# A change to a kernel

A Trainium2 kernel in Tile. Each change is traced through the code before it is run; then its result is given, and at the end why.

## The inputs

From the reference program:

~~~python
D_MODEL = 1024
BATCH = 1
SEQ = 512
DEPTH = 1
GRID_W = 64
CTX_LEN = 256
N_MIXERS = 4
D_FF = 4 * D_MODEL
N_MOD = 6
EPS = 1e-6
CONV_W = 3
HG_HEAD_DIM = 128
HG_HEADS = D_MODEL // HG_HEAD_DIM
HG_CHUNK = 32
S5_GROUP = 16
S5_GROUPS = D_MODEL // S5_GROUP
S5_STATE = 64
S5_DT_MIN = 1e-3
S5_DT_MAX = 1e-1
NA_HEADS = 16
NA_HEAD_DIM = D_MODEL // NA_HEADS
NA_ROWS = 8
NA_COLS = 16
NA_STRIP = 2 * NA_COLS
DEPTH_2 = 2
N_ATTN_HEADS = 8
HEAD_DIM = D_MODEL // 16
ATTN_DIM = N_ATTN_HEADS * HEAD_DIM
Q_BLOCK = 128
FORGET_BIAS_MEAN = 3.0
POOL_WINDOWS = (2, 4, 8, 16)
N_POOL_GROUPS = len(POOL_WINDOWS)
POOL_GROUP_DIM = D_MODEL // 8
POOL_DIM = N_POOL_GROUPS * POOL_GROUP_DIM
EVEN_IN_DIM = 3 * ATTN_DIM + N_ATTN_HEADS + POOL_DIM
EVEN_MIX_DIM = ATTN_DIM + POOL_DIM
CONV_DIM = D_MODEL
CONV_WIDTH = 31
D_FF_2 = 2816
FFN_CONV_WIDTH = 3
N_EVEN = (DEPTH_2 + 1) // 2
N_ODD = DEPTH_2 // 2
_drawn_inputs = setup_inputs
def setup_inputs(seed=0):
    out = dict(first_inputs(seed))
    for name, value in second_inputs(seed + 1).items():
        if name != "x":
            out[name + "_2"] = value
    return out
def setup_inputs(seed=0):
    import zlib
    import numpy as np
    out = dict(_drawn_inputs(seed))
    spreads = {}
    factors = {'norm_gains': 3.136,
     'even_q_norm_g_2': 6.268,
     'even_k_norm_g_2': 4.957,
     'odd_dw_b_2': 3.386,
     'odd_ln_b_2': 6.951,
     'ffn_conv_b_2': 3.341,
     'odd_norm_g_2': 3.405,
     'odd_ln_g_2': 3.218}
    for name, (base, spread) in spreads.items():
        noise = np.random.default_rng([zlib.crc32(name.encode()), seed]).standard_normal(out[name].shape)
        drawn = base * np.exp(spread * noise) if base else spread * noise
        out[name] = jnp.asarray(drawn.astype(out[name].dtype))
    for name, factor in factors.items():
        out[name] = (out[name] * factor).astype(out[name].dtype)
    return out
~~~

## The kernel

This version passes the check below. Parts that the changes do not touch are left out, as marked.

~~~python
import math
from contextlib import ExitStack
import concourse.bass as bass
import concourse.tile as tile
from concourse import mybir
from concourse._compat import with_exitstack
F32 = mybir.dt.float32
F32R = mybir.dt.float32r
I32 = mybir.dt.int32
AF = mybir.ActivationFunctionType
ALU = mybir.AluOpType
AX = mybir.AxisListType
P = 128
D = 1024
T = 512
KB = D // P
NT = T // P
EPS = 1e-6
NH = 8
DH = 64
DA = DH + 2
POOL_W = (2, 4, 8, 16)
FF = 2816
FB = FF // P
CW = 31
PAD = CW - 1
NLEAD = 7
N_STAGE = 3
N_SPLIT = 6
MASKED = -3.0e38
_COLS = [
# ... lines 32 to 37 left out
_OFF = {}
# ... lines 39 to 42 left out
NPAR = _n
SC_ORDER = [(KB * g + i) for i in range(KB) for g in (1, 2, 0)]
THIRDS = ((0, 11), (11, 22), (22, 32))
HALVES = ((0, 11), (11, 22))
def ksplit(k0, k1):
    n = -(-(k1 - k0) // 8)
    step = -(-(k1 - k0) // n)
    return [(k, min(k + step, k1)) for k in range(k0, k1, step)]
class Stream:
    def __init__(self, nc, pool, chunks, n_stage, n_split):
        self.nc, self.pool, self.chunks = nc, pool, chunks
        self.n_stage, self.n_split = n_stage, n_split
        self.staged, self.parts = {}, {}
        self.n_dma = self.n_cut = self.used = 0
        self.late = []
    def load(self, n):
        while self.n_dma < min(n, len(self.chunks)):
            ap = self.chunks[self.n_dma]
            w = ap.shape[-1]
            t = self.pool.tile([P, 1024], F32, tag="stage", name="stage", bufs=self.n_stage)
            self.nc.sync.dma_start(out=t[:, :w], in_=ap)
            self.staged[self.n_dma] = (t, w)
            self.n_dma += 1
    def cut(self, n, late=False):
        nc = self.nc
        while self.n_cut < min(n, len(self.chunks)):
            self.load(self.n_cut + 1)
            t, w = self.staged.pop(self.n_cut)
            hi = self.pool.tile([P, 1024], F32R, tag="whi", name="whi", bufs=self.n_split)
            lo = self.pool.tile([P, 1024], F32R, tag="wlo", name="wlo", bufs=self.n_split)
# ... lines 73 to 76 left out
        if not late:
            self.finish()
    def finish(self):
        for lo, t, hi in self.late:
            self.nc.vector.tensor_sub(lo, t, hi)
        self.late = []
        self.load(self.n_cut + self.n_stage)
    def take(self):
        self.cut(self.used + 1)
        p = self.parts.pop(self.used)
        self.used += 1
        return p
    def ahead(self, lag=1, late=False):
        self.cut(self.used + self.n_split - lag, late)
@with_exitstack
def fused(ctx: ExitStack, tc: tile.TileContext, a, out: bass.AP):
    nc = tc.nc
    V, S, PE, G = nc.vector, nc.scalar, nc.tensor, nc.gpsimd
    ctx.enter_context(tc.manual_schedule())
    const = ctx.enter_context(tc.tile_pool(name="const", bufs=1))
    xp = ctx.enter_context(tc.tile_pool(name="xp", bufs=1))
    yp = ctx.enter_context(tc.tile_pool(name="yp", bufs=8))
    xa = ctx.enter_context(tc.tile_pool(name="xa", bufs=16))
    wsp = ctx.enter_context(tc.tile_pool(name="wsp", bufs=1))
    wk = ctx.enter_context(tc.tile_pool(name="wk", bufs=7))
    small = ctx.enter_context(tc.tile_pool(name="small", bufs=2))
    psum = ctx.enter_context(tc.tile_pool(name="psum", bufs=8, space=bass.MemoryType.PSUM))
    def bank(name="ps"):
        return psum.tile([P, T], F32, tag="ps", name=name)
    def work(name="wk"):
        return wk.tile([P, T], F32, tag="wk", name=name)
# ... lines 108 to 114 left out
    def plan_mlp(w_in, w_out, parts, per, extra):
        n_in, total = 0, parts[-1][1]
        for k0, k1 in parts:
            upto = min(k1 + extra, total)
            for n in range(n_in * per, upto * per):
                chunks.append(w_in[n])
            n_in = max(n_in, upto)
            for n in range(KB):
                for p0, p1 in ksplit(k0, k1):
                    chunks.append(w_out[n][:, p0 * P:p1 * P])
# ... lines 125 to 142 left out
    W = Stream(nc, wsp, chunks, N_STAGE, N_SPLIT)
    cs = const.tile([P, KB], F32, name="cs")
    nc.sync.dma_start(out=cs, in_=a["c"])
    st = ExitStack()
    adap = st.enter_context(tc.tile_pool(name="adap", bufs=2))
    st1 = ExitStack()
    adap1 = st1.enter_context(tc.tile_pool(name="adap1", bufs=2))
    ada1 = {}
    N_ADA1 = 4
    def load_ada1(b):
        if b < KB:
            t = adap1.tile([P, 2, KB, P], F32, tag="ada1", name="ada1", bufs=N_ADA1)
            nc.sync.dma_start(out=t.rearrange("p m k c -> p (m k c)"), in_=a["ada1"][b])
            ada1[b] = t
    x = []
    for b in range(KB):
        t = xp.tile([P, T], F32, name=f"x{b}")
        nc.sync.dma_start(out=t, in_=a["x"][b])
        x.append(t)
    par = const.tile([P, NPAR], F32, name="par")
    for b in range(N_ADA1):
# ... lines 164 to 166 left out
        W.load(min(b + 1, N_STAGE))
    def col(name, j=0, n=1):
        o = _OFF[name] + j
        return par[:, o:o + n]
    ones = const.tile([P, P], F32, name="ones")
    V.memset(ones, 1.0)
    ident = const.tile([P, P], F32, name="ident")
    G.affine_select(out=ident, in_=ones, pattern=[[1, P]], base=0, channel_multiplier=-1,
                    compare_op=ALU.is_equal, fill=0.0)
    upper = const.tile([P, P], F32, name="upper")
    G.affine_select(out=upper, in_=ones, pattern=[[1, P]], base=0, channel_multiplier=-1,
                    compare_op=ALU.is_ge, fill=0.0)
    mask_f = const.tile([P, P], F32, name="mask_f")
    V.memset(mask_f, 0.0)
    G.affine_select(out=mask_f, in_=mask_f, pattern=[[-1, P]], base=0, channel_multiplier=1,
                    compare_op=ALU.is_ge, fill=MASKED)
    identr = const.tile([P, P], F32R, name="identr")
    V.tensor_copy(identr, ident)
    def rsqrt(src, n, scale, name, late=None, eps=True):
        v = src
        if eps:
            v = small.tile([P, 64], F32, tag="rv", name="rv")[:, :n]
            V.tensor_scalar(v, src, scale, EPS, op0=ALU.mult, op1=ALU.add)
        y = small.tile([P, 64], F32, tag=f"ry{name}", name="ry")[:, :n]
        V.tensor_scalar(y.bitcast(I32), v.bitcast(I32), 1, None, op0=ALU.logical_shift_right)
        hv = small.tile([P, 64], F32, tag="rh", name="rh")[:, :n]
        V.tensor_scalar(hv, v, -9.0 / 128.0, None, op0=ALU.mult)
        V.tensor_scalar(y.bitcast(I32), y.bitcast(I32), -1.0, float(0x5F3759DF), op0=ALU.mult, op1=ALU.add)
        t = small.tile([P, 64], F32, tag="rt", name="rt")[:, :n]
# ... lines 196 to 198 left out
        V.scalar_tensor_tensor(y, t, 5.0, y, op0=ALU.add, op1=ALU.mult)
        V.tensor_mul(t, y, y)
        V.tensor_scalar(y, y, 0.375, None, op0=ALU.mult)
# ... lines 202 to 204 left out
        V.scalar_tensor_tensor(y, t, 1.5, y, op0=ALU.add, op1=ALU.mult)
        return y
    class Sums:
        def __init__(self, slot):
            self.slot, self.acc, self.last = slot, None, None
        def _next(self):
            if self.acc is None:
                self.acc = wk.tile([P, T], F32, tag=f"acc{self.slot}", name="acc", bufs=1)
                return self.acc, False
            return work("term"), True
        def _add(self, t, last):
            if last:
                self.last = t
            else:
                V.tensor_add(self.acc, self.acc, t)
        def square(self, src, scale=1.0, later=False, last=False):
            t, more = self._next()
            S.activation(t, src, AF.Square, scale=scale)
            def end():
                if more:
                    self._add(t, last)
            return end if later else end()
        def product(self, u, g, w, last=False):
            t, more = self._next()
            V.scalar_tensor_tensor(t, u, g, w, op0=ALU.mult, op1=ALU.mult)
            if more:
                self._add(t, last)
        def plain(self, src, last=False):
            if self.acc is None:
                t, _ = self._next()
                S.copy(t, src)
            else:
                self._add(src, last)
    class Total:
        def __init__(self, m):
            self.m, self.ps = m, bank("ps_ss")
        def _products(self, t, o):
            for j in range(NT):
                PE.matmul(self.ps[:, o + j:o + j + 1], t[:, j * P:(j + 1) * P], ones[:, 0:1], start=True, stop=True)
        def begin(self):
            self._products(self.m.acc, 0)
            return self
        def copy(self):
            self.t = small.tile([P, NT], F32, tag="tot", name="tot", bufs=6)
            V.tensor_copy(self.t, self.ps[:, :NT])
            return self
        def last(self):
            self._products(self.m.last, NT)
            return self
        def end(self):
            V.tensor_add(self.t, self.t, self.ps[:, NT:2 * NT])
            return self.t
    def total(m):
        return Total(m).begin().copy().t
    def first_norm(tots, late=None):
        for t in tots:
            t.last()
        return rsqrt(tots[0].end(), NT, 1.0 / D, "n", late)
    def mean_eps(sxx):
        t = small.tile([P, NT], F32, tag="sxx", name="sxx")
        V.tensor_scalar(t, sxx, 1.0 / D, EPS, op0=ALU.mult, op1=ALU.add)
        return t
    def second_norm(r, tots, sxx):
        sxy, syy = tots[1].t, tots[2].t
        v = small.tile([P, NT], F32, tag="tn", name="tn")
        V.tensor_mul(v, r, syy)
        V.scalar_tensor_tensor(v, sxy, 2.0, v, op0=ALU.mult, op1=ALU.add)
        V.tensor_mul(v, v, r)
        V.scalar_tensor_tensor(v, v, 1.0 / D, sxx, op0=ALU.mult, op1=ALU.add)
        return rsqrt(v, NT, 1.0, "m", eps=False)
    def turned(r):
        ps = bank("ps_bc")
        for j in range(NT):
            PE.transpose(ps[:, j * P:(j + 1) * P], r[:, j:j + 1].to_broadcast([P, P]), ident)
        return ps
    def kept(ps):
        t = wk.tile([P, T], F32, tag="rbc", name="rbc", bufs=2)
        S.copy(t, ps)
        return t
    def spread(r):
        return kept(turned(r))
    def warm(n, src):
        ps = bank("ps_w")
        for _ in range(n):
            PE.matmul(ps, identr, src[0], start=True, stop=True)
    def part_pair(name, pool=None, tag="xa"):
        pool = pool or xa
        return (pool.tile([P, T], F32R, tag=tag, name=name + "h"), pool.tile([P, T], F32R, tag=tag, name=name + "l"))
    def cut_value(dst, src):
        S.copy(dst[0], src)
        V.tensor_sub(dst[1], src, dst[0].bitcast(F32))
    def cut_scaled(dst, src, g, p=P):
        S.activation(dst[0][:p], src, AF.Copy, scale=g)
        V.scalar_tensor_tensor(dst[1][:p], src, g, dst[0][:p].bitcast(F32), op0=ALU.mult, op1=ALU.subtract)
    def prod3(ps, w, o, act, first, last):
        hi, lo = w[0][:, o:o + P], w[1][:, o:o + P]
        PE.matmul(ps, hi, act[0], start=first, stop=False)
        PE.matmul(ps, hi, act[1], start=False, stop=False)
        PE.matmul(ps, lo, act[0], start=False, stop=last)
    def in_block(acts, between=None):
        w, ps = W.take(), bank()
        for k in range(KB):
            if between and k == KB - 1:
                between()
            prod3(ps, w, k * P, acts[k], k == 0, k == KB - 1)
        return ps
    def lead_blocks(acts_of, n):
# ... lines 312 to 325 left out
        return pss
    def out_block(acts, k0, k1, between=None):
        ps = bank()
        for p0, p1 in ksplit(k0, k1):
            w = W.take()
            for k in range(p0, p1):
                if between and k == k1 - 1:
                    between()
                prod3(ps, w, (k - p0) * P, acts[k], k == k0, k == k1 - 1)
        return ps
    mod = const.tile([P, 48], F32, name="mod")
    S.activation(cs, cs, AF.Silu)
    N_DVE = 4
    scale1 = const.tile([P, KB], F32, name="scale1")
    ah, mod_acc, mod_ps = {}, {}, {}
    def mod1_rows(b):
        if b >= KB:
            return
        t = ada1[b]
        acc = adap1.tile([P, 2, P], F32, tag="adacc0", name="adacc1", bufs=3)
        V.tensor_scalar(acc, t[:, :, 0, :], cs[:, 0:1], None, op0=ALU.mult)
        for k in range(1, N_DVE):
            V.scalar_tensor_tensor(acc, t[:, :, k, :], cs[:, k:k + 1], acc, op0=ALU.mult, op1=ALU.add)
        mod_acc.setdefault(b, []).append(acc)
    def mod1_rows2(b):
        if b >= KB:
            return
        t = ada1[b]
        acc = adap1.tile([P, 2, P], F32, tag="adacc1", name="adacc1", bufs=3)
        S.activation(acc, t[:, :, N_DVE, :], AF.Copy, scale=cs[:, N_DVE:N_DVE + 1])
        for k in range(N_DVE + 1, KB):
            pr = adap1.tile([P, 2, P], F32, tag="adapr", name="adapr", bufs=3)
            S.activation(pr, t[:, :, k, :], AF.Copy, scale=cs[:, k:k + 1])
            G.tensor_add(acc, acc, pr)
        mod_acc.setdefault(b, []).append(acc)
    def mod1_sum(b):
        ps = bank("ps_mod")
        for m in range(2):
            for i, acc in enumerate(mod_acc[b]):
                PE.matmul(ps[:, m:m + 1], acc[:, m, :], ones[:, 0:1], start=(i == 0), stop=(i == 1))
        del mod_acc[b], ada1[b]
        mod_ps[b] = ps
    def mod1_end(b):
        ps = mod_ps.pop(b)
        for m in range(2):
            V.tensor_add(mod[:, m * KB + b:m * KB + b + 1], ps[:, m:m + 1], col("ada_b", m * KB + b))
        V.scalar_tensor_tensor(scale1[:, b:b + 1], mod[:, KB + b:KB + b + 1], 1.0, col("g_pre", b),
                               op0=ALU.add, op1=ALU.mult)
        W.load(b + N_ADA1)
        load_ada1(b + N_ADA1)
    def normed(src, rbc):
        t = work("mt")
        V.tensor_mul(t, src, rbc)
        return t
    def modulated(t, sc, sh, b):
        av = work("mv")
        S.activation(av, t, AF.Identity, bias=sh, scale=sc)
        dst = part_pair(f"a{b}")
        S.copy(dst[0], av)
        return dst, av
    def modulated_first(t, sc, sh, b):
        dst = part_pair(f"a{b}")
        S.activation(dst[0], t, AF.Identity, bias=sh, scale=sc)
        av = work("mv")
        S.activation(av, t, AF.Identity, bias=sh, scale=sc)
        return dst, av
    def second_part(pair, v):
        V.tensor_sub(pair[1], v, pair[0].bitcast(F32))
        return pair
    def mod1(b):
        t = normed(x[b], rb)
        mod1_end(b)
        return modulated(t, scale1[:, b:b + 1], mod[:, b:b + 1], b)
# ... lines 399 to 403 left out
    sxx = total(nx)
    rb = spread(rsqrt(sxx, NT, 1.0 / D, "n"))
    sxx = mean_eps(sxx)
    mod1_sum(0)
# ... lines 408 to 410 left out
    for b in range(1, 3):
        mod1_rows(b)
        mod1_rows2(b)
    pss = [bank() for _ in range(NLEAD)]
    for b in range(KB):
        w = W.take()
        for n in range(NLEAD):
            prod3(pss[n], w, n * P, ah[b], b == 0, b == KB - 1)
            if b == 0 and n == 1:
                mod1_sum(1)
                m = mod1(1)
                W.cut(2)
                ah[1] = second_part(*m)
            if n == 4 and b + 2 < KB:
                mod1_sum(b + 2)
        if b + 2 < KB:
# ... lines 427 to 430 left out
            ah[b + 2] = second_part(*m)
        else:
            W.cut(W.used + 3)
    st1.close()
    st_u = ExitStack()
    ua = st_u.enter_context(tc.tile_pool(name="ua", bufs=16))
    ada2 = {}
    N_ADA2 = 32
    def load_ada2(i):
        if i < N_ADA2:
            t = adap.tile([P, 2, T], F32, tag="ada2", name="ada2", bufs=2)
            nc.sync.dma_start(out=t.rearrange("p k c -> p (k c)"), in_=a["ada2"][i])
            ada2[i] = t
    adacc = {}
    ada_next = [0]
    def step_ada2():
# ... lines 447 to 450 left out
        g, q = divmod(i, 4)
        t = ada2.pop(i)
        if q == 0:
            adacc[g] = adap.tile([P, T], F32, tag="adacc2", name="adacc2", bufs=2)
        acc = adacc[g]
        for kk in range(2):
            k = 2 * q + kk
            if k == 0:
                V.tensor_scalar(acc, t[:, 0, :], cs[:, 0:1], None, op0=ALU.mult)
            else:
                V.scalar_tensor_tensor(acc, t[:, kk, :], cs[:, k:k + 1], acc, op0=ALU.mult, op1=ALU.add)
        load_ada2(i + 2)
        if q == 3:
            full.append((g, blocks[0]))
    full, blocks = [], [0]
    def end_ada2(wait=2):
        blocks[0] += 1
        while full and blocks[0] >= full[0][1] + wait:
            g = full.pop(0)[0]
            acc = adacc.pop(g)
            ps = bank("ps_mod2")
            for j in range(4):
                PE.matmul(ps[:, j:j + 1], acc[:, j * P:(j + 1) * P], ones[:, 0:1], start=True, stop=True)
            o = 2 * KB + 4 * g
            V.tensor_add(mod[:, o:o + 4], ps[:, :4], col("ada_b", o, 4))
    for i in range(2):
        load_ada2(i)
    W.load(W.n_cut + 2)
    u1 = {}
    def conv3(i, pc, pv, pb):
        c_sb = work("c_sb")
        S.copy(c_sb, pc)
        cv = work("cv")
        V.tensor_mul(cv, pv, c_sb)
        o = work("cvo")
        S.activation(o, cv, AF.Copy, scale=col("sc_conv", KB + i))
        V.scalar_tensor_tensor(o[:, 1:], cv[:, :T - 1], col("sc_conv", i), o[:, 1:], op0=ALU.mult, op1=ALU.add)
        V.scalar_tensor_tensor(o[:, :T - 1], cv[:, 1:], col("sc_conv", 2 * KB + i), o[:, :T - 1],
                               op0=ALU.mult, op1=ALU.add)
        V.tensor_mul(o, o, pb)
        u1[i] = part_pair(f"u{i}", ua, "ua")
        cut_value(u1[i], o)
    conv3(0, *pss[0:3])
    conv3(1, *pss[3:6])
    todo = list(pss[6:])
    acts = [ah[k] for k in range(KB)]
    i = 2
    for n in range(len(SC_ORDER) - NLEAD):
        todo.append(in_block(acts))
        end_ada2()
        if len(todo) == 3:
            conv3(i, *todo)
            todo, i = [], i + 1
        W.ahead()
        for _ in range(2 if n % 4 == 3 else 1):
            step_ada2()
    gate1 = const.tile([P, KB], F32, name="gate1")
# ... lines 508 to 511 left out
    def y_sums(b, gate, src):
        g, last = gate[:, b:b + 1], b == KB - 1
        ny.square(src, last=last)
        nxy.product(src, g, x[b], last=last)
        nyy.square(src, g, last=last)
    def begin_totals():
        tots.extend(Total(n).begin() for n in (ny, nxy, nyy))
        for t in tots:
            t.copy()
    for b in range(KB):
        ps = in_block(acts, begin_totals if b == KB - 1 else None)
        if b < KB - 1:
            end_ada2(2 if b < KB - 2 else 0)
        if b == 0:
            V.tensor_mul(gate1, mod[:, 2 * KB:3 * KB], col("g_post", 0, KB))
        y[b] = yp.tile([P, 8 * DA], F32, tag="y", name="y")
        if b < KB - 1:
            W.ahead(1 if b < KB - 2 else 0)
        y_sums(b, gate1, ps)
        S.copy(y[b][:, :T], ps)
        if ada_next[0] < 24:
            step_ada2()
        if b == KB - 2:
            scale2 = const.tile([P, KB], F32, name="scale2")
            V.scalar_tensor_tensor(scale2, mod[:, 4 * KB:5 * KB], 1.0, col("g_pre_ff", 0, KB),
                                   op0=ALU.add, op1=ALU.mult)
    def ends():
        for t in tots[1:]:
            t.end()
    warm(6, u1[0])
    r1 = first_norm(tots, ends)
    rb = turned(r1)
    warm(9, u1[0])
    rb2 = turned(second_norm(r1, tots, sxx))
    warm(10, u1[0])
    st_u.close()
    def residual(b, gate, rb):
        t = normed(y[b][:, :T], rb)
        V.scalar_tensor_tensor(x[b], t, gate[:, b:b + 1], x[b], op0=ALU.mult, op1=ALU.add)
    hp = st.enter_context(tc.tile_pool(name="hp", bufs=24))
    hid = {}
    def relu2(n, ps):
        r = work("r")
        S.activation(r, ps, AF.Relu)
        sq = work("r2")
        V.tensor_mul(sq, r, r)
        hid[n] = part_pair(f"h{n}", hp, "hp")
        cut_value(hid[n], sq)
    ah, cur = {}, {}
    def mod2_a(k):
        if k < KB:
            residual(k, gate1, rb)
    def mod2_b(k):
        if k < KB:
            f = modulated if k else modulated_first
            cur[k] = f(normed(x[k], rb2), scale2[:, k:k + 1], mod[:, 3 * KB + k:3 * KB + k + 1], k)
    def mod2_c(k):
        mod2_a(k + 1)
        ah[k] = second_part(*cur.pop(k))
        mod2_b(k + 1)
        return ah[k]
    lead = 5
    mod2_a(0)
    mod2_b(0)
    for n, ps in enumerate(lead_blocks(mod2_c, lead)):
        relu2(n, ps)
        W.ahead(lead - 1 - n)
    acts = [ah[k] for k in range(KB)]
    n_in = lead
    y = {}
    nx, ny, nxy, nyy = Sums(3), Sums(0), Sums(1), Sums(2)
    gate2 = const.tile([P, KB], F32, name="gate2")
    for part, (k0, k1) in enumerate(THIRDS):
        upto = min(k1 + 1, THIRDS[-1][1])
        while n_in < upto:
            relu2(n_in, in_block(acts))
            W.ahead()
            n_in += 1
            end_ada2()
            step_ada2()
        if part == 1:
            V.tensor_mul(gate2, mod[:, 5 * KB:6 * KB], col("g_post_ff", 0, KB))
            for b in range(KB):
                nx.square(x[b])
        tots = []
        for b in range(KB):
            end = part == len(THIRDS) - 1 and b == KB - 1
            ps = out_block(hid, k0, k1, begin_totals if end else None)
            if part == 0:
                y[b] = yp.tile([P, 8 * DA], F32, tag="y", name="y")
                S.copy(y[b][:, :T], ps)
            else:
                V.tensor_add(y[b][:, :T], y[b][:, :T], ps)
            if part == 2 and b == 1:
                sx = mean_eps(total(nx))
            last = part == len(THIRDS) - 1
            if not end:
                W.ahead()
            if last:
                y_sums(b, gate2, y[b][:, :T])
    warm(6, hid[31])
    r1 = first_norm(tots)
    rb_ps = turned(r1)
    rb = kept(rb_ps)
    ends()
    warm(7, hid[31])
    st.close()
    xs = {}
    def to_even_a(b):
        if b < KB:
            residual(b, gate2, rb if b else rb_ps)
            xs[b] = part_pair(f"e{b}")
            S.activation(xs[b][0], x[b], AF.Copy, scale=col("g_even", b))
    def to_even(b):
        to_even_a(b + 1)
        V.scalar_tensor_tensor(xs[b][1], x[b], col("g_even", b), xs[b][0].bitcast(F32), op0=ALU.mult, op1=ALU.subtract)
    st = ExitStack()
    at = st.enter_context(tc.tile_pool(name="at", bufs=1))
    def tok_prod(pss, w, kk, k):
        for tt in range(NT):
            s = slice(tt * P, (tt + 1) * P)
            hi, lo = w[0][:, kk * T:(kk + 1) * T], w[1][:, kk * T:(kk + 1) * T]
            PE.matmul(pss[tt], xs[k][0][:, s], hi, start=(k == 0), stop=False)
            PE.matmul(pss[tt], xs[k][0][:, s], lo, start=False, stop=False)
            PE.matmul(pss[tt], xs[k][1][:, s], hi, start=False, stop=(k == KB - 1))
    pss = [bank() for _ in range(2 * NT)]
    to_even_a(0)
    for q in range(4):
# ... lines 640 to 644 left out
        if q == 2:
            maskr = at.tile([P, P], F32R, name="maskr")
            V.tensor_copy(maskr, mask_f)
            wf = at.tile([P, KB * NH], F32, name="wf")
            nc.sync.dma_start(out=wf, in_=a["w_f"])
            wfh = at.tile([P, KB * NH], F32R, name="wfh")
            wfl = at.tile([P, KB * NH], F32R, name="wfl")
            S.copy(wfh, wf)
            V.tensor_sub(wfl, wf, wfh.bitcast(F32))
        if q == 1:
            rtok = second_norm(r1, tots, sx)
        W.ahead(2)
    qk, ssqk = [], at.tile([P, 2 * NT * NH], F32, name="ssqk")
    for i, ps in enumerate(pss):
        t = yp.tile([P, NH, DA], F32, tag="y", name="qk")
        src = ps.rearrange("p (h d) -> p h d", h=NH)
        S.copy(t[:, :, :DH], src)
        sq = work("qsq").rearrange("p (h d) -> p h d", h=NH)
        S.activation(sq, src, AF.Square)
        V.tensor_reduce(ssqk[:, i * NH:(i + 1) * NH], sq, axis=AX.X, op=ALU.add)
        qk.append(t)
    qt, kt = qk[:NT], qk[NT:]
    pf = bank("ps_f")
    for k in range(KB):
        c = slice(k * NH, (k + 1) * NH)
        PE.matmul(pf[:NH], wfh[:, c], xs[k][0], start=(k == 0), stop=False)
        PE.matmul(pf[:NH], wfh[:, c], xs[k][1], start=False, stop=False)
        PE.matmul(pf[:NH], wfl[:, c], xs[k][0], start=False, stop=(k == KB - 1))
    fr = work("fr")
    S.copy(fr[:NH], pf[:NH])
    def gates():
        ps = bank("ps_ft")
        for tt in range(NT):
            PE.transpose(ps[:, tt * NH:(tt + 1) * NH], fr[:NH, tt * P:(tt + 1) * P], ident[:NH, :NH])
        fl = at.tile([P, NT * NH], F32, name="fl")
        for tt in range(NT):
            s = slice(tt * NH, (tt + 1) * NH)
            V.scalar_tensor_tensor(fl[:, s], ps[:, s], rtok[:, tt:tt + 1], col("bf", 0, NH), op0=ALU.mult, op1=ALU.add)
        fe = at.tile([P, NT * NH], F32, name="fe")
        S.activation(fe, fl, AF.Abs)
        S.activation(fe, fe, AF.Exp, scale=-1.0)
        S.activation(fe, fe, AF.Ln, bias=1.0)
        V.scalar_tensor_tensor(fl, fl, 0.0, fe, op0=ALU.min, op1=ALU.subtract)
        return fl
    def by_token(t, n):
        return t.unsqueeze(2).to_broadcast([P, NT, n])
    rr = at.tile([P, NT], F32, name="rr")
# ... lines 692 to 696 left out
    for i in range(2):
        s = rqk[:, i * NT * NH:(i + 1) * NT * NH].rearrange("p (t h) -> p t h", h=NH)
        V.tensor_mul(s, s, by_token(rtok, NH))
    V.tensor_scalar(rqk[:, :NT * NH], rqk[:, :NT * NH], 1.0 / math.sqrt(DH), None, op0=ALU.mult)
    for i, t in enumerate(qk):
        r = rqk[:, i * NH:(i + 1) * NH].unsqueeze(2).to_broadcast([P, NH, DH])
        V.tensor_mul(t[:, :, :DH], t[:, :, :DH], r)
    def heads_pair(c):
        return tuple(at.tile([P, T], F32R, tag=f"ma{c}{p}", name="ma") for p in "hl")
    rb = spread(rtok)
    mix = {}
    acts = [xs[k] for k in range(KB)]
    mixed = {}
    for g, w in reversed(list(enumerate(POOL_W))):
        ps = in_block(acts)
        u = work("u")
        V.tensor_mul(u, ps, rb)
        W.ahead()
        if g == 3:
            fl = gates()
        s = u
        step = 1
        while step < w:
            s2 = work("us")
            V.tensor_add(s2[:, step:], s[:, step:], s[:, :T - step])
            V.tensor_copy(s2[:, :step], s[:, :step])
            s, step = s2, 2 * step
        m = work("um")
        V.scalar_tensor_tensor(m, s, 1.0 / w, u, op0=ALU.mult, op1=ALU.subtract)
        V.tensor_mul(m[:, :16], s[:, :16], col("inv", 16 * g, 16))
        V.tensor_sub(m[:, :16], m[:, :16], u[:, :16])
        mixed[g] = heads_pair(g)
        cut_value(mixed[g], m)
    def sum_gates():
        pc = bank("ps_c")
        for tt in range(NT):
            o = pc[:, tt * NH:(tt + 1) * NH]
            for i in range(tt):
                PE.matmul(o, ones, fl[:, i * NH:(i + 1) * NH], start=(i == 0), stop=False)
            PE.matmul(o, upper, fl[:, tt * NH:(tt + 1) * NH], start=(tt == 0), stop=True)
        for tt in range(NT):
            c = pc[:, tt * NH:(tt + 1) * NH].unsqueeze(2)
            V.tensor_copy(qt[tt][:, :, DH:DH + 1], c)
            G.memset(qt[tt][:, :, DH + 1:DA], 1.0)
            G.memset(kt[tt][:, :, DH:DH + 1], 1.0)
            V.tensor_scalar(kt[tt][:, :, DH + 1:DA], c, -1.0, None, op0=ALU.mult)
    QT = {}
    def prep(h):
# ... lines 745 to 747 left out
        if h == 0:
            place = [at.tile([P, NT, T], F32R, tag=t, name=t) for t in ("pth", "ptl")]
        for n, (ts_, g, nm) in enumerate(((qt, "qg", "q"), (kt, "kg", "k"))):
            ps = bank("ps_t")
            for tt in range(NT):
                PE.transpose(ps[:DA, tt * P:(tt + 1) * P], ts_[tt][:, h, :], ident)
            dst = part_pair(nm) if h else tuple(t[:, n, :] for t in place)
            cut_scaled(dst, ps[:DA, :], col(g)[:DA], DA)
            r.append(dst)
        QT[h] = r
    pv = [bank() for _ in range(NT)]
    for q in range(4):
        w = W.take()
        for kk in range(2):
            tok_prod(pv, w, kk, 2 * q + kk)
        if q == 2:
            sum_gates()
            prep(0)
        W.ahead(1 if q < 3 else 0)
    vs = []
    def cut_values():
        for tt in range(NT):
            v = (at.tile([P, T], F32R, name=f"vh{tt}"), at.tile([P, T], F32R, name=f"vl{tt}"))
            cut_scaled(v, pv[tt], rtok[:, tt:tt + 1])
            vs.append(v)
    prob = {}
    AT = {0: (0, 3 * P), 1: (1, 0), 2: (0, 0), 3: (2, 0)}
    def tri(name):
        b = [bank(name) for _ in range(3)]
        return [b[AT[i][0]][:, AT[i][1]:AT[i][1] + (i + 1) * P] for i in range(NT)]
    def scores(h):
        (qh, ql), (kh, kl) = QT.pop(h)
        pss = tri("ps_s")
        nm = small.tile([P, NT], F32, tag="nm", name="nm")
        for i in range(NT):
            n = (i + 1) * P
            s = slice(i * P, n)
            ps = pss[i]
            PE.matmul(ps, qh[:DA, s], kh[:DA, :n], start=True, stop=False)
            PE.matmul(ps, qh[:DA, s], kl[:DA, :n], start=False, stop=False)
            PE.matmul(ps, ql[:DA, s], kh[:DA, :n], start=False, stop=False)
            PE.matmul(ps[:, s], identr, maskr, start=False, stop=True)
        for i, ps in enumerate(pss):
            V.tensor_reduce(nm[:, i:i + 1], ps, axis=AX.X, op=ALU.max, negate=True)
        prob[h] = (pss, nm)
    def exps(h):
        pss, nm = prob[h]
        l = small.tile([P, NT], F32, tag="l", name="l")
        ts = []
        for i in range(NT):
            p = at.tile([P, (i + 1) * P], F32, tag=f"p{i}", name="p", bufs=2)
            S.activation(p, pss[i], AF.Exp, bias=nm[:, i:i + 1], accum_out=l[:, i:i + 1])
            ts.append(p)
        V.reciprocal(l, l)
        prob[h] = (ts, l)
    def shares(h):
        ts, l = prob[h]
        for i, p in enumerate(ts):
            S.activation(p, p, AF.Copy, scale=l[:, i:i + 1])
        prob[h] = ts
    PT = {}
    def turn(h):
        if h < 0:
            return
        th, tl = [at.tile([P, NT, T], F32R, tag=t, name=t) for t in ("pth", "ptl")]
        pss = tri("ps_p")
        for i, p in enumerate(prob.pop(h)):
            for j in range(i + 1):
                PE.transpose(pss[i][:, j * P:(j + 1) * P], p[:, j * P:(j + 1) * P], ident)
        for i in range(NT):
            src = pss[i].rearrange("p (j q) -> p j q", q=P)
            dh, dl = th[:, :i + 1, i * P:(i + 1) * P], tl[:, :i + 1, i * P:(i + 1) * P]
            S.copy(dh, src)
            V.tensor_sub(dl, src, dh.bitcast(F32))
        PT[h] = (th, tl)
    mixa = {}
    def values(h):
        if h < 0:
            return
        th, tl = PT.pop(h)
        ps = bank("ps_o")
        c, r = h // 2, h % 2
        cc = slice(c * P, (c + 1) * P)
# ... lines 831 to 838 left out
        rows = slice(r * DH, (r + 1) * DH)
        dh, dl = mixa[c][0][rows], mixa[c][1][rows]
        S.copy(dh, ps[rows])
        V.tensor_sub(dl, ps[rows], dh.bitcast(F32))
    def pool_out():
        w = W.take()
        for g in reversed(range(4)):
            ps = bank("ps_y")
            prod3(ps, w, g * P, mixed[g], True, True)
            mix[4 + g] = part_pair(f"mp{g}")
            cut_scaled(mix[4 + g], ps, col("pool_scale", g))
        W.ahead()
    def half_out(b):
        if b % 2 == 0:
            half_out.w = W.take()
        ps = bank()
        for k in range(4):
            prod3(ps, half_out.w, ((b % 2) * 4 + k) * P, mix[4 + k], k == 0, k == 3)
        V.tensor_add(x[b], x[b], ps)
        if b % 2 == 1:
            W.ahead()
    for h in range(NH):
        scores(h)
# ... lines 862 to 866 left out
        if h == 0:
            pool_out()
        else:
            half_out(h - 1)
        shares(h)
        values(h - 1)
    nxt = {"n": Sums(0), "x": {}}
    def residual_next(b, ps, gain):
        V.tensor_add(x[b], x[b], ps)
        n = nxt["x"][b] = part_pair(f"n{b}")
        g = col(gain, b)
        S.activation(n[0], x[b], AF.Copy, scale=g)
        square = nxt["n"].square(x[b], later=True)
        finish_next()
        def end():
            V.scalar_tensor_tensor(n[1], x[b], g, n[0].bitcast(F32), op0=ALU.mult, op1=ALU.subtract)
            square()
        nxt["end"] = end
    def finish_next():
        end = nxt.pop("end", None)
        if end:
            end()
    turn(NH - 1)
    half_out(KB - 1)
    ws = [W.take(), W.take()]
    lead = [bank() for _ in range(4)]
    def att_out(b, ps, k, w):
        prod3(ps, w, ((b % 2) * 4 + k) * P, mixa[k], k == 0, k == 3)
# ... lines 895 to 898 left out
    for b in range(KB):
        if b < 4:
            ps = lead[b]
            att_out(b, ps, 3, ws[b // 2])
        else:
            if b % 2 == 0:
                w = W.take()
            ps = bank()
            for k in range(4):
                att_out(b, ps, k, w)
        if b % 2 == 1 and b > 1:
            W.ahead(0, True)
        residual_next(b, ps, "g_ffn0")
        if b == KB - 1:
            finish_next()
        W.finish()
    st.close()
    def ffn(l, next_gain):
        nonlocal nxt
        st = ExitStack()
        hp = st.enter_context(tc.tile_pool(name=f"hp{l}", bufs=24))
# ... lines 920 to 923 left out
        hid = {}
        def pair(n, pg, pv, rb):
            both = []
            for ps, j in ((pg, n), (pv, FB + n)):
                z = work("z")
                V.tensor_mul(z, ps, rb)
                o = work("zo")
                S.activation(o, z, AF.Identity, bias=col(fcb, j), scale=col(fcw, 2 * 2 * FB + j))
                both.append((z, o, j))
            for s in (1, 2):
                for z, o, j in both:
                    V.scalar_tensor_tensor(o[:, s:], z[:, :T - s], col(fcw, (2 - s) * 2 * FB + j), o[:, s:],
                                           op0=ALU.mult, op1=ALU.add)
            g, v = both[0][1], both[1][1]
            S.activation(g, g, AF.Silu)
            V.tensor_mul(v, v, g)
            hid[n] = part_pair(f"f{n}", hp, "hp")
            cut_value(hid[n], v)
        n_in = 0
        for part, (k0, k1) in enumerate(HALVES):
            upto = min(k1 + 1, FB)
            if n_in == 0:
                def act_of(k):
                    nonlocal rb
                    if k == 1:
                        W.ahead(4)
                    elif k == KB - 1:
                        rb = rsqrt(total(norm), NT, 1.0 / D, "n")
                    return acts[k]
                rb = None
                ps = lead_blocks(act_of, 4)
                rb = spread(rb)
                pair(0, ps[0], ps[1], rb)
                W.ahead(2)
                pair(1, ps[2], ps[3], rb)
                W.ahead(0)
                n_in = 2
            while n_in < upto:
                pg, pv = in_block(acts), in_block(acts)
                pair(n_in, pg, pv, rb)
                W.ahead()
                n_in += 1
            for b in range(KB):
                ps = out_block(hid, k0, k1)
                if part == 0:
                    V.tensor_add(x[b], x[b], ps)
                elif next_gain:
                    residual_next(b, ps, next_gain)
                    if b == KB - 1:
                        finish_next()
                else:
                    V.tensor_add(x[b], x[b], ps)
                    nc.sync.dma_start(out=out[b], in_=x[b])
                W.ahead()
        st.close()
    ffn(0, "g_odd")
    st = ExitStack()
    cp = st.enter_context(tc.tile_pool(name="cp", bufs=2))
    acts = [nxt["x"][k] for k in range(KB)]
    norm = nxt["n"]
    nxt = {"n": Sums(0), "x": {}}
    N_DIAG = 14
    n_pe = [14] * 7 + [28]
    whi = cp.tile([P, CW * KB], F32R, name="dwh", bufs=1)
    wlo = cp.tile([P, CW * KB], F32R, name="dwl", bufs=1)
    S.copy(whi, col("dw_w", 0, CW * KB))
    V.tensor_sub(wlo, col("dw_w", 0, CW * KB), whi.bitcast(F32))
    wh32, wl32 = whi.bitcast(F32), wlo.bitcast(F32)
    mean = const.tile([P, P], F32, name="mean")
    V.memset(mean, -1.0 / P)
    touch = small.tile([P, 1], F32, tag="touch", name="touch")
    V.memset(touch, 0.0)
    pivot = cp.tile([P, T], F32R, name="pivot", bufs=1)
    n1, n2 = Sums(1), Sums(2)
    cu = {}
    def glu(i, pa, pg, rb):
        t = work("gt")
        V.tensor_mul(t, pg, rb)
        S.activation(t, t, AF.Sigmoid)
        va = work("ga")
        V.tensor_mul(va, pa, rb)
        u = cp.tile([P, PAD + T], F32, tag="cu", name="cu")
        G.memset(u[:, :PAD], 0.0)
        V.tensor_mul(u[:, PAD:], va, t)
        uh = cp.tile([P, PAD + T], F32R, tag="cuh", name="cuh")
        ul = cp.tile([P, PAD + T], F32R, tag="cul", name="cul")
        S.copy(uh, u)
        V.tensor_sub(ul, u, uh.bitcast(F32))
        cu[i] = (u, uh, ul)
    y = {}
    def diagonal(j):
        dh = cp.tile([P, P], F32R, tag="dh", name="dh", bufs=N_DIAG)
        dl = cp.tile([P, P], F32R, tag="dl", name="dl", bufs=N_DIAG)
        S.activation(dh, ident, AF.Copy, scale=wh32[:, j:j + 1])
        S.activation(dl, ident, AF.Copy, scale=wl32[:, j:j + 1])
        return dh, dl
    ps_dw, early = {}, {}
    def prepare(i):
        early[i] = [diagonal(i * CW + k) for k in range(min(N_DIAG, n_pe[i]))]
    def taps(i, between=None):
        _, uh, ul = cu[i]
        ps = ps_dw[i] = bank("ps_dw")
        n, res = n_pe[i], None
        for k in range(n):
            if between and k == n - 6:
                res = between()
            dh, dl = early[i][k] if k < N_DIAG else diagonal(i * CW + k)
            s = slice(k, k + T)
            PE.matmul(ps, dh, uh[:, s], start=(k == 0), stop=False)
            PE.matmul(ps, dh, ul[:, s], start=False, stop=False)
            PE.matmul(ps, dl, uh[:, s], start=False, stop=(i == 0 and k == n - 1))
        if i > 0:
            PE.matmul(ps, identr, pivot, start=False, stop=True)
        return res
    def dwconv(i):
        u, ps, n = cu.pop(i)[0], ps_dw.pop(i), n_pe[i]
        o = yp.tile([P, 8 * DA], F32, tag="y", name="y")[:, :T]
        def tap(k):
            return u[:, k:k + T], col("dw_w", i * CW + k)
        o2 = work("o2")
        u_n, w_n = tap(n)
        V.tensor_scalar(o2, u_n, w_n, col("dw_b", i), op0=ALU.mult, op1=ALU.add)
        V.scalar_tensor_tensor(o2, *tap(n + 1), o2, op0=ALU.mult, op1=ALU.add)
        if i == KB - 1:
            for k in range(n + 2, CW):
                V.scalar_tensor_tensor(o2, *tap(k), o2, op0=ALU.mult, op1=ALU.add)
            V.tensor_add(o, o2, ps)
        else:
            for m, k in enumerate(range(n + 2, CW)):
                t = o2 if m % 2 else o
                V.scalar_tensor_tensor(t, *tap(k), t if m else ps, op0=ALU.mult, op1=ALU.add)
            V.tensor_add(o, o, o2)
        y[i] = o
        if i > 0:
            ln_sums(i)
    def ln_sums(i):
        last = i == KB - 1
        n1.plain(y[i], last=last)
        n2.square(y[i], last=last)
    def make_pivot():
        ps = bank("ps_mu")
        PE.matmul(ps, mean, y[0], start=True, stop=True)
        S.copy(pivot, ps)
        V.tensor_add(y[0], y[0], pivot.bitcast(F32))
        ln_sums(0)
    rb = None
    for i in range(KB):
        pa = in_block(acts)
        if rb is None:
            r = rsqrt(total(norm), NT, 1.0 / D, "n")
        pg = in_block(acts)
        if rb is None:
            rb = spread(r)
        glu(i, pa, pg, rb)
        W.ahead()
        if i == 2:
            make_pivot()
        if i > 0:
            taps(i - 1)
        prepare(i)
        if i > 0:
            dwconv(i - 1)
    def begin_sums():
        return [Total(n).begin().copy() for n in (n1, n2)]
    sums = taps(KB - 1, begin_sums)
    S.activation(touch, touch, AF.Silu)
    dwconv(KB - 1)
    warm(8, acts[0])
    s1, s2 = [n.last().end() for n in sums]
    nm = small.tile([P, NT], F32, tag="lm", name="lm")
    V.tensor_scalar(nm, s1, -1.0 / D, None, op0=ALU.mult)
    sq = small.tile([P, NT], F32, tag="lq", name="lq")
    V.tensor_scalar(sq, s2, 1.0 / D, EPS, op0=ALU.mult, op1=ALU.add)
    var = small.tile([P, NT], F32, tag="lv", name="lv")
    V.tensor_mul(var, nm, nm)
    V.scalar_tensor_tensor(var, var, -1.0, sq, op0=ALU.mult, op1=ALU.add)
    r = rsqrt(var, NT, 1.0, "n", eps=False)
    warm(8, acts[0])
    rb = turned(r)
    V.tensor_mul(nm, nm, r)
    nb = turned(nm)
    warm(8, acts[0])
    sl = {}
    st.close()
    slp = st.enter_context(tc.tile_pool(name="slp", bufs=16))
    cur = {}
    def ln_a(i):
        if i < KB:
            t = work("lt")
            V.tensor_mul(t, y[i], rb)
            V.tensor_add(t, t, nb)
            sl[i] = part_pair(f"s{i}", slp, "sl")
            if i == 0:
                S.activation(sl[i][0], t, AF.Silu, bias=col("ln_b", i), scale=col("ln_g", i))
            S.activation(t, t, AF.Silu, bias=col("ln_b", i), scale=col("ln_g", i))
            if i > 0:
                S.copy(sl[i][0], t)
            cur[i] = t
    def ln_b(i):
        ln_a(i + 1)
        return second_part(sl[i], cur.pop(i))
    lead = 4
    ln_a(0)
    pss = lead_blocks(ln_b, lead)
    acts = [sl[k] for k in range(KB)]
    for b in range(KB):
        ps = pss[b] if b < lead else in_block(acts)
        W.ahead(max(lead - 1 - b, 0), True)
        residual_next(b, ps, "g_ffn1")
        if b == KB - 1:
            finish_next()
        W.finish()
    st.close()
    ffn(1, None)
def _blocks(w):
    k, n = w.shape
    return w.reshape(k // P, P, n // P, P).transpose(2, 1, 0, 3).reshape(n // P, P, k)
def _columns(v):
    return v.reshape(-1, P).T
def _layout(np, i):
# ... lines 1144 to 1152 left out
    r["ada1"] = ada[:, :, :2].transpose(3, 1, 2, 0, 4).reshape(KB, P, 2 * KB * P)
    rest = f["ada_w"][0][:, 2 * D:].reshape(4, 2, P, 8, T)
    r["ada2"] = rest.transpose(3, 0, 2, 1, 4).reshape(32, P, 2 * T)
    r["mlp_in"] = _blocks(f["mlp_w_in"][0])
    r["mlp_out"] = _blocks(f["mlp_w_out"][0])
    w = f["even_w_in_2"][0]
    for n, name in enumerate(("w_q", "w_k", "w_v")):
        s = w[:, n * T:(n + 1) * T].reshape(4, 2, P, T)
        r[name] = s.transpose(0, 2, 1, 3).reshape(4, P, 2 * T)
# ... lines 1162 to 1175 left out
    inv = np.zeros((4, 16), np.float32)
    for g, w in enumerate(POOL_W):
        inv[g] = 1.0 / np.minimum(np.arange(1, 17), w)
    cols = {
# ... lines 1180 to 1182 left out
        "g_ffn1": _columns(f["ffn_norm_g_2"][1]), "pool_scale": _columns(f["even_pool_scale_2"][0]),
        "dw_w": f["odd_dw_w_2"][0].reshape(CW, KB, P).transpose(2, 1, 0).reshape(P, KB * CW),
        "dw_b": _columns(f["odd_dw_b_2"][0]), "ln_g": _columns(f["odd_ln_g_2"][0]), "ln_b": _columns(f["odd_ln_b_2"][0]),
        "bf": np.broadcast_to(f["even_b_f_2"][0][None], (P, NH)),
        "inv": np.broadcast_to(inv.reshape(1, 64), (P, 64)),
    }
    for n, name in enumerate(("g_pre", "g_post", "g_pre_ff", "g_post_ff")):
        cols[name] = _columns(f["norm_gains"][0, n])
    for name, src in (("qg", "even_q_norm_g_2"), ("kg", "even_k_norm_g_2")):
        g = f[src][0]
        cols[name] = np.concatenate([g, one, np.zeros(P - DA, np.float32)])[:, None]
    for l in range(2):
        cols[f"fcw{l}"] = _columns(f["ffn_conv_w_2"][l])
# ... lines 1196 to 1198 left out
def kernel(**inputs):
# ... lines 1200 to 1207 left out
    for name, v in laid.items():
        arrays[f"in_{name}"] = v
        args[name] = nc.dram_tensor(f"in_{name}", v.shape, _mybir.dt.from_np(v.dtype), kind="ExternalInput").ap()
    out = nc.dram_tensor("out_0", (KB, P, T), F32, kind="ExternalOutput").ap()
# ... lines 1212 to 1217 left out
~~~

## The check

Each version is built for the chip and then run in the instruction-level simulator with its race detector on. The run must end, and the outputs must be finite and agree with the reference within bounds. A version can fail by a data race, a semaphore race, a deadlock, NaN or inf, wrong values, a read of memory that it has not written, or a refusal by the build. The simulator fills memory that was never written with NaN and refuses most reads of bytes that still belong to an earlier tile. Tile gives a tile its slot at its first write; tiles of one tag take their slots in the order in which the code first writes them, while other ready work may be reordered; a deadlock over slots is found when the kernel is built. The race detector takes semaphore waits and drains, with what follows from them, as order. Queue order serves between TensorE's matmuls and transposes, except in the row-tile case below; on another engine it does not order a compute instruction's write after an earlier compute instruction's read, whatever the distance. It also counts as data races, when nothing orders them, two engines on one PSUM bank and 32-partition quadrant, reads included; two matmuls from different row tiles of one tiling mode into one bank and quadrant; and two Pool instructions in which different Q7 cores both read or both write the same 16 partitions, the cores being counted from each operand's start partition. A wait on an engine's compute instruction covers its earlier compute instructions. Most reads of SBUF or PSUM bytes last written under another tensor's name are refused, padding included.

## Change 1, to the kernel above

~~~diff
--- before.py
+++ after.py
@@ -982,8 +982,8 @@
     acts = [nxt["x"][k] for k in range(KB)]
     norm = nxt["n"]
     nxt = {"n": Sums(0), "x": {}}
-    N_DIAG = 14
-    n_pe = [14] * 7 + [28]
+    N_DIAG = 10
+    n_pe, n_pool = [11]+[9]*4+[11,13,20], [8]*7+[6]
     whi = cp.tile([P, CW * KB], F32R, name="dwh", bufs=1)
     wlo = cp.tile([P, CW * KB], F32R, name="dwl", bufs=1)
     S.copy(whi, col("dw_w", 0, CW * KB))
@@ -996,20 +996,36 @@
     pivot = cp.tile([P, T], F32R, name="pivot", bufs=1)
     n1, n2 = Sums(1), Sums(2)
     cu = {}
+    def tap(i, k):
+        return cu[i][0][:, k:k + T], col("dw_w", i * CW + k)
+    po, o2s = {}, {}
+    def pool_first(i):
+        po[i] = cp.tile([P, T], F32, tag="po", name="po")
+        return po[i]
+    def pool_tap(i, k):
+        u, w = tap(i, k)
+        pr = cp.tile([P, T], F32, tag="pr", name="pr", bufs=3)
+        S.activation(pr, u, AF.Copy, scale=w)
+        G.tensor_add(po[i], po[i], pr)
     def glu(i, pa, pg, rb):
-        t = work("gt")
-        V.tensor_mul(t, pg, rb)
-        S.activation(t, t, AF.Sigmoid)
+        V.tensor_mul(pg, pg, rb)
+        S.activation(pg, pg, AF.Sigmoid)
         va = work("ga")
         V.tensor_mul(va, pa, rb)
-        u = cp.tile([P, PAD + T], F32, tag="cu", name="cu")
+        u = cp.tile([P, PAD + T], F32, tag="cu", name="cu", bufs=3)
         G.memset(u[:, :PAD], 0.0)
-        V.tensor_mul(u[:, PAD:], va, t)
+        V.tensor_mul(u[:, PAD:], va, pg)
+        W.ahead(1, True)
         uh = cp.tile([P, PAD + T], F32R, tag="cuh", name="cuh")
         ul = cp.tile([P, PAD + T], F32R, tag="cul", name="cul")
         S.copy(uh, u)
+        W.finish()
         V.tensor_sub(ul, u, uh.bitcast(F32))
         cu[i] = (u, uh, ul)
+        u, w = tap(i, n_pe[i] + n_pool[i])
+        o2s[i] = bank("o2")
+        S.activation(o2s[i], u, AF.Copy, scale=w)
+        G.tensor_scalar(pool_first(i), *tap(i, n_pe[i]), col("dw_b", i), op0=ALU.mult, op1=ALU.add)
     y = {}
     def diagonal(j):
         dh = cp.tile([P, P], F32R, tag="dh", name="dh", bufs=N_DIAG)
@@ -1019,41 +1035,44 @@
         return dh, dl
     ps_dw, early = {}, {}
     def prepare(i):
-        early[i] = [diagonal(i * CW + k) for k in range(min(N_DIAG, n_pe[i]))]
-    def taps(i, between=None):
+        diags = early.setdefault(i, [])
+        k, n = n_pe[i] + 1, n_pe[i] + n_pool[i]
+        for j in range(max(min(N_DIAG, n_pe[i]), n - k)):
+            if len(diags) < min(N_DIAG, n_pe[i]):
+                diags.append(diagonal(i * CW + len(diags)))
+            if k + j < n:
+                pool_tap(i, k + j)
+    def taps(i, k0=0, k1=CW, between=None):
         _, uh, ul = cu[i]
-        ps = ps_dw[i] = bank("ps_dw")
-        n, res = n_pe[i], None
-        for k in range(n):
-            if between and k == n - 6:
+        if k0 == 0:
+            ps_dw[i] = bank("ps_dw")
+        ps, n, res = ps_dw[i], n_pe[i], None
+        for k in range(k0, min(k1, n)):
+            if between and k == k0 + 1:
                 res = between()
             dh, dl = early[i][k] if k < N_DIAG else diagonal(i * CW + k)
             s = slice(k, k + T)
             PE.matmul(ps, dh, uh[:, s], start=(k == 0), stop=False)
             PE.matmul(ps, dh, ul[:, s], start=False, stop=False)
-            PE.matmul(ps, dl, uh[:, s], start=False, stop=(i == 0 and k == n - 1))
-        if i > 0:
+            PE.matmul(ps, dl, uh[:, s], start=False, stop=(i < 2 and k == n - 1))
+        if i > 1 and k1 >= n:
             PE.matmul(ps, identr, pivot, start=False, stop=True)
         return res
     def dwconv(i):
-        u, ps, n = cu.pop(i)[0], ps_dw.pop(i), n_pe[i]
+        ps, n = ps_dw.pop(i), n_pe[i] + n_pool[i]
         o = yp.tile([P, 8 * DA], F32, tag="y", name="y")[:, :T]
-        def tap(k):
-            return u[:, k:k + T], col("dw_w", i * CW + k)
-        o2 = work("o2")
-        u_n, w_n = tap(n)
-        V.tensor_scalar(o2, u_n, w_n, col("dw_b", i), op0=ALU.mult, op1=ALU.add)
-        V.scalar_tensor_tensor(o2, *tap(n + 1), o2, op0=ALU.mult, op1=ALU.add)
-        if i == KB - 1:
-            for k in range(n + 2, CW):
-                V.scalar_tensor_tensor(o2, *tap(k), o2, op0=ALU.mult, op1=ALU.add)
-            V.tensor_add(o, o2, ps)
-        else:
-            for m, k in enumerate(range(n + 2, CW)):
-                t = o2 if m % 2 else o
-                V.scalar_tensor_tensor(t, *tap(k), t if m else ps, op0=ALU.mult, op1=ALU.add)
-            V.tensor_add(o, o, o2)
+        o2 = o2s.pop(i)
+        rest = list(range(n + 1, CW))
+        for m, k in enumerate(rest[:-1]):
+            t = ps if m % 2 and i < KB - 1 else o2
+            V.scalar_tensor_tensor(t, *tap(i, k), t, op0=ALU.mult, op1=ALU.add)
+        V.tensor_add(o2, o2, po.pop(i))
+        V.scalar_tensor_tensor(o, *tap(i, rest[-1]), o2, op0=ALU.mult, op1=ALU.add)
+        V.tensor_add(o, o, ps)
+        del cu[i]
         y[i] = o
+        if i == 1:
+            V.tensor_add(o, o, pivot.bitcast(F32))
         if i > 0:
             ln_sums(i)
     def ln_sums(i):
@@ -1067,6 +1086,7 @@
         V.tensor_add(y[0], y[0], pivot.bitcast(F32))
         ln_sums(0)
     rb = None
+    early[0] = [diagonal(j) for j in range(n_pe[0])]
     for i in range(KB):
         pa = in_block(acts)
         if rb is None:
@@ -1075,17 +1095,19 @@
         if rb is None:
             rb = spread(r)
         glu(i, pa, pg, rb)
-        W.ahead()
+        W.ahead(0)
+        if i > 0:
+            taps(i - 1)
         if i == 2:
             make_pivot()
-        if i > 0:
-            taps(i - 1)
         prepare(i)
+        if i == KB - 1:
+            taps(i, 0, 16)
         if i > 0:
             dwconv(i - 1)
     def begin_sums():
         return [Total(n).begin().copy() for n in (n1, n2)]
-    sums = taps(KB - 1, begin_sums)
+    sums = taps(KB - 1, 16, CW, begin_sums)
     S.activation(touch, touch, AF.Silu)
     dwconv(KB - 1)
     warm(8, acts[0])
~~~

### Trace

1. Hunks in order.
 - Constants: `N_DIAG` goes 14 → 10 (it is also `bufs` of tags `dh` and `dl`); `n_pe` = [11,9,9,9,9,11,13,20]; new `n_pool` = [8]*7+[6].
 - Helpers: `tap`, `pool_first` (tag `po`, 2 slots) and `pool_tap` (tag `pr`, 3 slots; ScalarE product, GpSimd add).
 - `glu`: the gate is computed in bank `pg`; `cu` gets 3 slots; `W.ahead(1, True)` and `W.finish()` surround the `uh` copy; a new bank `o2s[i]`; the first GpSimd tap goes into `po`.
 - `prepare`: interleaves diagonals and pool taps. `taps`: takes a range `k0..k1`; the pivot product moves to i > 1.
 - `dwconv`: sums in PSUM banks `o2` and `ps`, adds `po`, adds `pivot` for i = 1.
 - Main loop: `early[0] = [diagonal(j) for j in range(n_pe[0])]` before it; `taps` before `make_pivot`; the last block's taps are split at 16.

2. Tap coverage.
 - Block 0: PE takes 0..10, `po` is initialised with tap 11, `pool_tap` covers 12..18, ScalarE writes tap 19 into `o2`, VectorE takes 20..30.
 - Block 3: PE 0..8, GpSimd 9..16, ScalarE 17, VectorE 18..30.
 - Block 7: PE 0..19, GpSimd 20..25, ScalarE 26, VectorE 27..30.
 - `prepare(0)` runs max(10, 7) trips and issues seven pool taps; block 7 runs ten and issues five.
 Each tap occurs once, and the bias once in `po`. No value fault here.

3. Is the pivot applied once per block? `make_pivot` at i = 2 reads `y[0]`, written by `dwconv(0)` at i = 1. Block 0 gets it in `make_pivot`; block 1 through `if i == 1: V.tensor_add(o, o, pivot.bitcast(F32))` in `dwconv(1)`, which follows `make_pivot` in the same trip. Blocks 2..7 get it from `PE.matmul(ps, identr, pivot, ...)`. `stop=(i < 2 and k == n - 1)` agrees. For block 7, `taps(7, 0, 16)` has 16 < 20 and skips the pivot; `taps(7, 16, CW)` runs 16..19 and adds it. `between` fires at k = 17, so `sums` is set. Closed.

4. Are the operands legal? The GpSimd calls name only `po`, `pr`, `u` and parameter columns, all SBUF. The Trainium skill's PSUM page gives GpSimd no PSUM access, and none is asked for. The same page allows a VectorE instruction one PSUM tensor input. `V.tensor_mul(pg, pg, rb)` has `rb` from `spread`, in SBUF; `V.tensor_mul(u[:, PAD:], va, pg)` has `va` in SBUF. In `dwconv`, `*tap(i, k), t` has one PSUM input, and `V.tensor_add(o, o, ps)` one. All PSUM writes are F32. Legal.

5. Are the new tiles written before they are read? `o2` is written whole by `S.activation(o2s[i], u, AF.Copy, scale=w)` and `po` whole by `G.tensor_scalar`. `u` is whole after the memset and the VectorE product. `ps` is whole after the k = 0 matmul with `start=True`, and VectorE adds into it after the group's last matmul. These are tile accesses, so Tile orders them, bank sharing included. Both inputs and the output of the `G.tensor_add` start at partition 0, so each core stays on its own 16 partitions. Closed.

6. Space and ordinary slots. `cp` gains 4 KiB (`po`), 6 KiB (`pr`) and about 2.1 KiB (`cu`), and loses 4 KiB of diagonals. It then holds about 39 KiB, below the 48 KiB of `hp` (24 × 2 KiB), which `ffn` opens over the same outer pools and which is closed by then. `po[i]` needs a slot while only `po[i-1]` is alive: two suffice. `uh` and `ul` of block i-2 were last read by `taps(i-2)` in trip i-1. Banks at the widest trip are `pa`, `pg`, two `o2`, two `ps_dw`: six of eight.

7. Weight stream. Before `glu(0)`, `ffn` left `n_cut = used + 5`; two takes follow, so `W.ahead(1, True)` cuts two chunks, with three staged. Later trips cut one there and one in `W.ahead(0)`. `W.finish()` does the held-back subtractions before the next matmul group is written. Part of `cut` is left out; nothing printed makes this a cycle.

8. Diagonal slots. `diagonal` allocates `dh` and `dl` with `bufs=N_DIAG`, now 10, and its two `S.activation` calls are the first writes. `prepare` bounds itself by `min(N_DIAG, n_pe[i])`; the new line does not: `range(n_pe[0])` is 0..10, eleven pairs.
 - j = 0..9 fill slots 0..9 of each tag.
 - j = 10 needs an eleventh `dh` slot before its ScalarE write.
 Which access frees slot 0? Tile 0 is read by `early[i][k] if k < N_DIAG` in `taps(0)` at k = 0: `PE.matmul(ps, dh, uh[:, s], ...)`, `PE.matmul(ps, dh, ul[:, s], ...)`. That call stands in trip i = 1.

9. What must happen before that matmul? It reads `uh` of block 0, written by `S.copy(uh, u)` in `glu(0)`. That copy is on ScalarE and stands after the eleven diagonals. `u` itself also needs `S.activation(pg, pg, AF.Sigmoid)` and `spread`'s `S.copy(t, ps)`, both ScalarE, both later.
 So in written order on ScalarE: `diagonal(10)` waits for slot 0 → slot 0 waits for `taps(0)` k = 0 → that waits for `S.copy(uh, u)` → that stands behind `diagonal(10)`. This is a closed cycle.

10. Could reordering break it? If the copy and the sigmoid passed the blocked diagonal, `taps(0)` would free slot 0 and the unused eleventh pair would be written late; `taps(0)` at k = 10 builds its own pair because 10 < 10 is false. The kernel enters `tc.manual_schedule()`, and its hand-placed `late`, `finish` and `ahead` calls make sense for engine queues kept as written. With that order nothing on ScalarE can pass. The builder's treatment of this call is not printed, so some doubt remains.

11. Other diagonal uses. `taps(0)` and `taps(5)` at k = 10, `taps(6)` at k = 10..12 and block 7's k = 10..19 reuse slots whose matmuls stand earlier in the code. `prepare(i)` follows `taps(i-1)`, so its ten fit. For block 0, `prepare(0)` finds eleven entries and adds none. Only the line before the loop oversubscribes the tags.

12. Weighing. Values, operand rules, PSUM use and space close. The one fault is eleven live diagonal pairs on ten slots, whose release depends on later ScalarE work. A deadlock over slots is expected to be found when the kernel is built, ahead of any simulated fault. The remaining chance is a scheduler that lets later ScalarE work past the blocked write.

Verdict before the run: it deadlocks (chance of passing: 22 in 100).

### Result

The version deadlocked.

~~~text
DeadlockException: Deadlock detected!
Tile stage_9294 (needed by I-9295, InstDMACopy from kernel.py::63) is waiting for a slot of tag 'stage' (without tag= or offset=, a tile's tag is its name) of pool 'wsp' (bufs=3); all of that tag's slots are held by stage_9081, stage_9135, stage_9137.
Tile dh_9192 (needed by I-9194, InstActivation from kernel.py::1033) is waiting for a slot of tag 'dh' (without tag= or offset=, a tile's tag is its name) of pool 'cp' (bufs=10); all of that tag's slots are held by dh_9152, dh_9156, dh_9160, dh_9164, dh_9168, dh_9172, dh_9176, dh_9180, dh_9184, dh_9188.
If the tiles on a line above must be live at the same time, raise bufs= for their tag or give some of them another tag.
  line 1234, in kernel: with _tile.TileContext(nc) as tc:
~~~

## Trying a fix

Steps 8 and 9 found this fault. `dh_9192` is the eleventh `dh` tile; `dh_9152` to `dh_9188` hold all ten slots (`bufs=10`). The blocked `stage_9294` is likely its consequence. A repair must bound the early list by `N_DIAG`; `taps(0)` already builds tap 10.

~~~diff
--- before.py
+++ after.py
@@ -1087,5 +1087,5 @@
         ln_sums(0)
     rb = None
-    early[0] = [diagonal(j) for j in range(n_pe[0])]
+    early[0] = [diagonal(j) for j in range(min(N_DIAG, n_pe[0]))]
     for i in range(KB):
         pa = in_block(acts)
~~~

Ten early pairs fill ten slots, and tap 10 gets its pair inside `taps(0)`, after the matmuls of tap 0 that free a slot. `prepare(0)` then adds no pair, and the SBUF total is unchanged. The remaining risk is a second fault hidden behind the deadlock: the weight stream around `W.ahead(1, True)` has left-out lines, and the sums in PSUM have not yet run. Neither shows a cycle or race in the printed code. Chance of passing: 86 in 100.

The patched version passed the check.

The run confirms that bounding the early list ends the deadlock, the `stage` wait included; the version was not run on a chip. The patch cures the fault and drops only a pair that nothing reads, since `taps(0)` builds its own pair for tap 10. "A repair must bound the early list" is too strong: `N_DIAG = 11` would fit by the count, at 1 KiB more SBUF (not run). That the `stage` line was a consequence rested partly on left-out lines of `cut`.

## Why change 1 failed

A tile whose tag has all its slots held waits for the last use of an earlier tile, and where written order on the filling engine is kept, as here, that order decides whether that use can be reached. The rule is in the code's slots per tag and in the message. Before the change, early diagonals came only from `prepare`, bounded by `min(N_DIAG, n_pe[i])`. The build stops while the instructions are being ordered, so nothing reaches a chip.

The trace in hindsight. The forecast was right; steps 8 and 9 decided it. Step 11 has one wrong count: "so its ten fit" holds for blocks 5 to 7 only; for blocks 1 to 4 `min(N_DIAG, n_pe[i])` is nine, so the fit itself stands. Step 10 rested on a guess about `tc.manual_schedule()`; the deadlock settles that ScalarE work did not overtake the blocked diagonal here. Step 7 found no cycle in the stream's printed lines, and the patched version, which leaves the stream alone, passed.

To carry over. When a change builds a list of tiles ahead of the loop that consumes them, compare its length with `bufs` of the tag, and where the list is longer, check whether the uses that free its first slot depend, directly or through other engines, on the write that would wait for the slot or on work kept behind that write.
